# A change to a kernel

A Trainium2 kernel in raw Bass. Each change is traced through the code before it is run; then its result is given, and at the end why.

## The inputs

From the reference program:

~~~python
D_MODEL = 1024
BATCH = 1
SEQ = 256
DEPTH = 1
HEAD_DIM = 64
BRANCH_WIDTH = D_MODEL // 2
N_BRANCH = 3
CONV_WIDTH = BRANCH_WIDTH
CONV_K = 3
FOX_HEADS = BRANCH_WIDTH // HEAD_DIM
SWA_HEADS = BRANCH_WIDTH // HEAD_DIM
SWA_KV_HEADS = 2
SWA_GROUP = SWA_HEADS // SWA_KV_HEADS
WINDOW = 128
BLOCK = 128
N_BUCKETS = 32
MAX_DISTANCE = WINDOW
MEM_LEN = 256
X_HEADS = 4
X_HEAD_DIM = D_MODEL // X_HEADS
_FF_RAW = -(-8 * D_MODEL // 3)
D_FF = -(-_FF_RAW // 256) * 256
IN_COLS = (3 * CONV_WIDTH + 3 * FOX_HEADS * HEAD_DIM + FOX_HEADS
           + (SWA_HEADS + 2 * SWA_KV_HEADS) * HEAD_DIM + N_BRANCH * D_MODEL)
RMS_EPS = 1e-6
NEG_INF = -1e30
HG_HEADS = 8
HG_KEY_DIM = 128
HG_VAL_DIM = D_MODEL // HG_HEADS
HG_KEY = HG_HEADS * HG_KEY_DIM
HG_VAL = HG_HEADS * HG_VAL_DIM
HG_CHUNK = 64
SG_GROUPS = 8
SG_GROUP_DIM = 64
SG_WIDTH = SG_GROUPS * SG_GROUP_DIM
SG_CHUNK = 128
FFN_HIDDEN = ((8 * D_MODEL // 3 + 255) // 256) * 256
PLE_DIM = 256
EPS = 1e-6
def setup_inputs(seed=0):
    out = dict(first_inputs(seed))
    for name, value in second_inputs(seed + 1).items():
        if name != "x":
            out[name + "_2"] = value
    return out
def setup_inputs(seed=0):
    import zlib
    import numpy as np
    out = dict(_drawn_inputs(seed))
    spreads = {}
    factors = {'sink': 7.578,
     'xattn_norm_g': 4.187,
     'mem_norm_g': 2.726,
     'hg_norm_2': 2.713,
     'sg_ln_g_2': 2.677,
     'sg_ln_b_2': 5.68}
    for name, (base, spread) in spreads.items():
        noise = np.random.default_rng([zlib.crc32(name.encode()), seed]).standard_normal(out[name].shape)
        drawn = base * np.exp(spread * noise) if base else spread * noise
        out[name] = jnp.asarray(drawn.astype(out[name].dtype))
    for name, factor in factors.items():
        out[name] = (out[name] * factor).astype(out[name].dtype)
    return out
~~~

## The kernel

This version passes the check below. Parts that the changes do not touch are left out, as marked.

~~~python
import numpy as np
import concourse.bass as bass
from concourse import mybir
F32 = mybir.dt.float32
F32R = mybir.dt.float32r
U8 = mybir.dt.uint8
ALU = mybir.AluOpType
ACT = mybir.ActivationFunctionType
X_AXIS = mybir.AxisListType.X
P = 128
T = 256
EPS = 1e-6
NEG = -1e30
KB = 1024
BASE = 16896
UNIT = 2048
RAW = 3
SPLIT = 3
PIECES = 11
# ... lines 20 to 25 stand in the diff
G_AT = {}
for _name, _n in G_ROWS:
    G_AT[_name] = sum(n for x, n in G_ROWS[:[g[0] for g in G_ROWS].index(_name)])
G_N = sum(n for _, n in G_ROWS)
def constants():
# ... lines 31 to 57 left out
        self.sem, self.n, self.at = nc.alloc_semaphore(name), 0, {}
        self.counted = False
    def up(self, what):
        self.n += 1
        assert self.at.get(what, self.n) == self.n, what
        self.at[what] = self.n
        return self.sem, 1
    def on(self, what):
        return self.sem, self.at[what] if self.counted else 1
# ... lines 67 to 69 left out
    def then_inc(self, *_):
        return self
# ... lines 72 to 76 left out
def build(nc, d, out):
    def at(name, shape, dt, kb):
        return nc.alloc_sbuf_tensor_at(name, shape, dt, offset=BASE + int(kb * KB))
    def pair(name, nk, kb):
        two = at(name, [P, 2, nk, T], F32R, kb)
        return two[:, 0], two[:, 1], two
    def sem(name):
        return nc.alloc_semaphore(name)
    raw = [at(f"raw{i}", [P, UNIT], F32, 8 * i) for i in range(RAW)]
    whi = [at(f"whi{i}", [P, UNIT], F32R, 24 + 8 * i) for i in range(SPLIT)]
    wlo = [at(f"wlo{i}", [P, UNIT], F32R, 48 + 8 * i) for i in range(SPLIT)]
    HA = pair("ha", 8, 72)
    GC = at("gc", [P, P], F32, 88)
    ident = at("ident", [P, P], F32, 88.5)
    ones = at("ones", [P, P], F32, 89)
# ... lines 92 to 94 left out
    Rm = at("rm", [P, T], F32, 93)
# ... lines 96 to 99 left out
    X = at("xres", [P, 8, T], F32, 96)
# ... lines 101 to 131 left out
    nsq = at("nsq", [P, 8, T], F32, 164)
    nh = at("nh", [P, 8, T], F32, 174)
# ... lines 134 to 137 left out
    PR = pair("pr", 22, 104)
    silu = [at(f"silu{i}", [P, 2, T], F32, 148 + 2 * i) for i in range(4)]
    prod = [at(f"prod{i}", [P, 2, T], F32, 156 + 2 * i) for i in range(4)]
# ... lines 141 to 164 left out
    gb = at("gb", [P, 8, T], F32, 180)
    AO = (at("ao_hi", [P, 8, T], F32R, 188), at("ao_lo", [P, 8, T], F32R, 196))
    npre = at("npre", [P, 8, T], F32, 182)
    R2 = at("r2", [P, T], F32, 206)
    h2 = at("h2", [P, 8, T], F32, 164)
# ... lines 170 to 182 stand in the diff
    fb = sc[0:16, 16:17]
    sel = sc[0:16, 40:64]
    lbc = sc[:, 100:116]
    lbm = sc[:, 116:132]
    omb = sc[:, 132:148]
# ... lines 188 to 191 left out
    banks = [nc.alloc_psum_tensor(f"ps{i}", [P, 1024], F32) for i in range(4)]
# ... lines 193 to 196 left out
    def split_sums(s):
        two = banks[s][:, :].rearrange("p (m u t) -> p m u t", u=2, t=T)
        return two[:, :, 0, :], two[:, :, 1, :]
    def wide(ap):
        return ap.rearrange("p (m t) -> p m t", t=T)
    def rows4(R, nm=4):
        return R[:, :].unsqueeze(1).broadcast_to([P, nm, T])
    def g_col(name, k):
        return GC[:, G_AT[name] + k:G_AT[name] + k + 1]
# ... lines 206 to 210 left out
    s_raw = [sem(f"ld_raw{i}") for i in range(RAW)]
    signals = []
    def signal(name):
        signals.append(Signal(nc, name))
        return signals[-1]
    unit_done, half_done = signal("pe_unit"), signal("pe_half")
    pe_turn, pe_sum, pe_score, pe_val = (signal(f"pe_{n}") for n in ("turn", "sum", "score", "value"))
    hi_done, a_split, a_evac, a_stat, a_soft, a_mix = (signal(f"act_{n}") for n in (
        "hi", "split", "evac", "stat", "soft", "mix"))
# ... lines 220 to 229 stand in the diff
    def rows_in(nk):
        return lambda r: r.rearrange("p (k n) -> p k n", k=nk)
    def cols(w, c0, n, nk_total, step=None):
        step = step or UNIT // n
        view = w.rearrange("(k p) n -> p k n", p=P)
        got = []
        for k0 in range(0, nk_total, step):
            nk = min(step, nk_total - k0)
            got.append((unit_of([(rows_in(nk), view[:, k0:k0 + nk, c0:c0 + n])], nk, n), k0, nk))
        return got
    def cols2(w, c0a, c0b, nk_total):
        view = w.rearrange("(k p) n -> p k n", p=P)
        got = ([], [])
        for k0 in range(0, nk_total, 4):
            for c, g in ((c0a, got[0]), (c0b, got[1])):
                g.append((unit_of([(rows_in(4), view[:, k0:k0 + 4, c:c + 512])], 4, 512), k0, 4))
        return list(got)
    def flat(name):
        return d[name].rearrange("a k n -> (a k) n")
# ... lines 249 to 256 left out
    for k0 in (0, 4):
        parts = []
        for kk in range(4):
# ... lines 260 to 275 left out
    U["mk0"], U["mk1"] = (cols(w_kv, 512 * i, 512, 8) for i in range(2))
    U["xq0"], U["xq1"] = (cols(flat("w_xq"), 512 * i, 512, 8) for i in range(2))
    U["mv0"], U["mv1"] = (cols(w_kv, 1024 + 512 * i, 512, 8) for i in range(2))
    U["xo0"], U["xo1"] = cols2(flat("w_xo"), 0, 512, 8)
    def ffn_units(b, gate, up, down):
        for i in range(PIECES):
# ... lines 282 to 287 stand in the diff
        U[f"ff{i}"], U[f"fb{i}"] = cols(w2, 1024 + 512 * i, 512, 8), cols(w2, 2048 + 512 * i, 512, 8)
    gate_units(0)
    U["hq0"] = cols(w2, 0, 512, 8)
    U["zv"], U["zu"] = cols(w2, 5632, 512, 8), cols(w2, 5120, 512, 8)
    for i in range(2):
        U[f"zi{i}"] = cols(w2, 3072 + 512 * i, 512, 8)
# ... lines 294 to 296 left out
    U["zg1"] = cols(w2, 4608, 512, 8)
    for i in range(2):
        U[f"gb{i}"] = cols(w2, 7168 + 512 * i, 512, 8)
    for i in range(2):
        U[f"wb{i}"] = cols(flat("w_b_2"), 512 * i, 512, 4)
# ... lines 302 to 311 stand in the diff
            return 0
        units_b = U["hq0"][0][0] + 2 <= n < U["pg0"][0][0]
# ... lines 314 to 320 stand in the diff
        return half_done.on((name, 0)) if j == 0 else whole(name)
    LEVEL = [0] + LEVELS + [128]
    def halves(ap, h):
        w = ap.rearrange("p m (b u h) -> p (m b) u h", u=2, h=h)
        return w[:, :, 0, :], w[:, :, 1, :]
    heads = [("fox", h) for h in range(8)] + [("swa", h) for h in (0, 4, 1, 5, 2, 6, 3, 7)]
    def sync(e):
        def fetch(n):
            if n >= len(units):
                return
            if n >= RAW:
                e.wait_ge(*lo_dve.on(n - RAW))
                if pool_part(n - RAW):
                    e.wait_ge(*lo_pool.on(n - RAW))
            parts, nk, ncol = units[n]
            for where, src in parts:
                e.dma_start(where(raw[n % RAW][:, 0:nk * ncol]), src).then_inc(s_raw[n % RAW], 16)
        def fetch_for(*names):
            for name in names:
                for u, _, _ in U[name]:
                    fetch(u + 2 + RAW)
# ... lines 342 to 349 left out
        for name, n in G_ROWS[2:]:
            src = d[name]
            src = src.rearrange("a b n -> (a b) n") if len(src.shape) == 3 else src
            src = src.rearrange("a (k p) -> (a k) p", p=P) if len(src.shape) == 2 else src.rearrange(
                "(k p) -> k p", p=P)
            e.dma_start(g_tm[G_AT[name]:G_AT[name] + n, :], src).then_inc(s_g, 16)
# ... lines 356 to 362 left out
        for i, (u, _, _) in enumerate(U["fq"]):
# ... lines 364 to 376 left out
        e.wait_ge(*v_split.on(("y", 15)))
# ... lines 378 to 385 left out
        def gating_loads():
            e.wait_ge(*v_split.on(("ox", 3)))
# ... lines 388 to 393 left out
        def ffn(b):
            for i in range(PIECES):
                fetch_for(f"{b}g{i}", f"{b}u{i}")
                if b == "a" and i == 0:
# ... lines 398 to 403 stand in the diff
        for k in range(2):
# ... lines 405 to 415 stand in the diff
                k0 = 4 * i + 2 * j
                e.wait_ge(*a_evac.on(("y", i, j)))
                e.dma_start(ov[:, :, k0 * P:k0 * P + T], y_tm[:, :, k0 * P:k0 * P + T]).then_inc(s_out, 16)
        e.wait_ge(s_out, 64)
    def fetch_for_pair(e, fetch, name, k):
        for i in range(2):
            fetch(U[f"{name}{i}"][k][0] + 2 + RAW)
    def tensor(e):
        def weights(n):
            parts, nk, ncol = units[n]
            _, h, l = slots(n)
            view = "p (k n) -> p k n"
            return h.rearrange(view, k=nk), l.rearrange(view, k=nk)
        def arrived(n):
            e.wait_ge(*lo_dve.on(n))
            if pool_part(n):
                e.wait_ge(*lo_pool.on(n))
        def unit(name, i, H, s, ready=None, free=None, K=8, nm=4, width=P, off=0):
            n, k0, nk = U[name][i]
            wh, wl = weights(n)
            hi_x, lo_x = H[0], H[1]
            ps = banks[s]
            if free is not None:
                e.wait_ge(*free)
            arrived(n)
            tiles = [(m, kk) for kk in range(nk) for m in range(nm)]
            if k0 + nk == K:
                tiles.sort()
            last_wait = None
            for at_, (m, kk) in enumerate(tiles):
                k = k0 + kk
                if ready is not None and ready(k) != last_wait and m == 0:
                    last_wait = ready(k)
                    e.wait_ge(*last_wait)
                for j, (a, b) in enumerate(((wh, hi_x), (wh, lo_x), (wl, hi_x))):
                    mm = e.matmul(ps[0:width, m * T:(m + 1) * T], a[:, kk, m * width:(m + 1) * width], b[:, off + k, :],
                                  start=k == 0 and j == 0 and m % 2 == 0, stop=k == K - 1 and j == 2,
                                  skip_group_check=True)
                if at_ == len(tiles) - 1:
# ... lines 455 to 478 stand in the diff
                unit(name, i, H, s, ready, free if i == 0 else None, K, **kw)
                if between is not None:
                    between(i)
        def both(names, H, ss, ready=None, frees=(None, None), between=None, K=8, **kw):
            for i in range(len(U[names[0]])):
                for g in range(2):
                    unit(names[g], i, H, ss[g], ready, frees[g] if i == 0 else None, K, **kw)
                    if between is not None:
                        between(2 * i + g)
        def unit_tm(name, i, H, s, free=None, ncol=512):
            n, k0, nk = U[name][i]
            wh, wl = weights(n)
            if free is not None:
                e.wait_ge(*free)
# ... lines 493 to 499 left out
            mm.then_inc(*unit_done.up(("unit", n)))
        def turn(name, src, s, g, free):
            if free is not None:
                e.wait_ge(*free)
            for k in range(4):
# ... lines 505 to 507 left out
                if k % 2:
                    mm.then_inc(*pe_turn.up((name, g, k // 2)))
        def rows_of(name, s, free):
            e.wait_ge(*free)
            for t_ in range(2):
                e.wait_ge(*v_stat.on(("diag", name, t_)))
                mm = e.matmul(banks[s][:, t_ * P:(t_ + 1) * P], ones[:, :], n_tm[:, 0, t_ * P:(t_ + 1) * P],
                              start=t_ == 0, stop=True, skip_group_check=True)
            mm.then_inc(*pe_sum.up(f"rows {name}"))
        def column_sums(name, buf, s, free, n, ready):
            e.wait_ge(*free)
            for k in range(n):
                if k % 2 == 0:
# ... lines 521 to 526 stand in the diff
        e.wait_ge(*v_stat.on("constants"))
        keep_busy(8)
        e.wait_ge(s_g0, 32)
        e.wait_ge(s_id, 16)
        e.transpose(banks[3][:, 512:528], g_tm[0:16, :], ident[0:16, 0:16]).then_inc(*pe_turn.up("gains a"))
# ... lines 532 to 536 left out
        n, _, _ = U["fq"][0]
        wh, wl = weights(n)
        e.wait_ge(*a_split.on(("x", 0)))
        e.wait_ge(*hi_done.on(n))
        for j, (a, b) in enumerate(((wh, HA[0]), (wh, HA[1]), (wl, HA[0]))):
            if j == 1:
                e.wait_ge(*v_split.on(("x", 0)))
# ... lines 544 to 549 left out
        mm.then_inc(*unit_done.up(("unit", n)))
# ... lines 551 to 555 left out
        e.matmul(banks[3][0:8, 0:384], relb, small[:, 0:384], start=True, stop=True).then_inc(*pe_sum.up("rel"))
# ... lines 557 to 561 left out
        e.transpose(banks[3][:, 512:512 + G_N], g_tm[0:G_N, :], ident[0:G_N, 0:G_N]).then_inc(*pe_turn.up("gains b"))
# ... lines 563 to 631 left out
        n, _, _ = U["skv"][0]
        wh, wl = weights(n)
# ... lines 634 to 672 left out
        def h_ready(name):
            return lambda k: v_split.on((name, k // 2))
# ... lines 675 to 694 left out
        def x_values(h):
# ... lines 696 to 698 left out
            if h == 2:
                e.wait_ge(*v_split.on(("ox", 0)))
# ... lines 701 to 713 left out
        e.wait_ge(*a_stat.on(("ln", "xattn")))
# ... lines 715 to 730 left out
        unit("xo0", 0, OX, 1, ox_ready, a_evac.on(("mv0", 1)))
        x_values(3)
        unit("xo1", 0, OX, 0, ox_ready, a_evac.on(("mv1", 1)))
        unit("xo0", 1, OX, 1, ox_ready)
        unit("xo1", 1, OX, 0, ox_ready)
# ... lines 736 to 743 stand in the diff
                    for g in range(8):
                        mm = e.transpose(banks[2][:, g * P:(g + 1) * P], ws[:, g, :], ident[:, :])
                    mm.then_inc(*pe_turn.up("ws"))
                if i == 0:
                    column_sums(name, nsq, sums_bank, sums_free, 2, lambda k: v_stat.on(("fold", name)))
# ... lines 749 to 755 left out
        for i in range(4):
            free = (v_evac.on("ag9"), v_evac.on("au9"), v_stat.on(("ad", 0)), v_stat.on(("ad", 1)))[i]
            piece(f"ad{i}", PR, i % 2, (lambda k: v_split.on(("prod a", k // 2))) if i == 0 else None, free, K=22)
        def mix_scores(i, n):
            h, b = LEVEL[n], n % 2
            Q_ = q if h == 0 else Qt[b]
            if h == 0:
                e.wait_ge(*v_mix.on(("q", i)))
                e.wait_ge(*v_mix.on(("k0", i)))
            else:
                e.wait_ge(*(a_mix.on(("k1", i)) if h == 1 else a_mix.on(("kup", i, n))))
                e.wait_ge(*v_mix.on(("qt", i, n)))
            for w in range(2):
                wq_ = 1 - w if h == 128 else w
                if n >= 1:
                    e.wait_ge(*mix_taken(i, n - 1, w))
                elif i == 1:
                    e.wait_ge(*mix_taken(0, 8, w))
# ... lines 774 to 776 left out
                mm.then_inc(*pe_score.up(("mix", i, n, w)))
# ... lines 778 to 830 left out
        e.wait_ge(*a_mix.on(("ln", 0, 1)))
# ... lines 832 to 837 left out
        mm.then_inc(*pe_sum.up("spatial"))
# ... lines 839 to 845 left out
        linear("ga1", HA, 1, None, v_evac.on("wb1"), lambda i: mixer(1, 9 + i))
        def ao_ready(k):
            return v_split.on(("ao", k // 4, k % 4 // 2))
        unit("wa0", 0, AO, 0, ao_ready, a_stat.on(("tanh", "ga0")))
        mixer(1, 11)
# ... lines 851 to 858 stand in the diff
            for t_ in range(2):
# ... lines 860 to 881 stand in the diff
            for j in range(2):
                k0 = 4 * i + 2 * j
                e.wait_ge(*v_stat.on(("out", i, j)))
                for t_ in range(2):
# ... lines 886 to 888 left out
                mm.then_inc(*pe_turn.up(("out", i, j)))
    def x_out(h):
        return Sb[h // 2] if h % 2 else Ob
    def mix_taken(i, n, w):
        h = LEVEL[n]
        return a_mix.on(("am", i, n, w)) if h in (0, 64, 128) else v_mix.on(("am", i, n, w))
    def scalar(e):
        def hi(n):
            if n >= len(units):
# ... lines 898 to 905 stand in the diff
                for u, _, _ in U[name]:
                    hi(u + 2)
        def tables(name):
            e.preload_act_table_set(name)
        def scaled_hi(name, H_, g, src2, gain):
            for k in range(2):
                mm = e.activation(H_[0][:, 2 * g + k, :], src2(k), ACT.Copy, scale=gain(2 * g + k))
            mm.then_inc(*a_split.up((name, g)))
        def norm_hi(name, H_, gname, s, g, js=(0, 1)):
            for j in js:
                e.wait_ge(*pe_turn.on((name, g, j)))
                scaled_hi(name, H_, 2 * g + j, lambda k: banks[s][:, (2 * j + k) * T:(2 * j + k + 1) * T],
                          lambda c: g_col(gname, c))
        def rs_tm(name, src, col):
            for t_ in range(2):
                e.activation(n_tm[:, t_, :], src[:, t_, :], ACT.Square,
                             accum_out=sc[:, col + t_:col + t_ + 1]).then_inc(*a_stat.up(("square", name, t_)))
            e.wait_ge(*a_stat.on(("square", name, 1)))
            e.activation(sc[:, col:col + 2], sc[:, col:col + 2], ACT.Ln, bias=epsc,
                         scale=1.0 / 1024).then_inc(*a_stat.up(("ln", name)))
            e.wait_ge(*a_stat.on(("ln", name)))
            e.activation(sc[:, col:col + 2], sc[:, col:col + 2], ACT.Exp, bias=zero,
                         scale=-0.5).then_inc(*a_stat.up(("rs", name)))
        def evac_tm(name, s, dst, col=None):
            e.wait_ge(*whole(name))
            for t_ in range(2):
                e.activation(dst(t_), banks[s][:, t_ * 512:t_ * 512 + 512], ACT.Copy,
                             scale=1.0 if col is None else sc[:, col + t_:col + t_ + 1]).then_inc(*a_evac.up((name, t_)))
        def squares(name, src, buf, ready, scale_of=None):
            for g in range(4):
                e.wait_ge(*ready(g))
                if scale_of is None:
                    mm = e.activation(buf[:, 2 * g:2 * g + 2, :], src[:, 2 * g:2 * g + 2, :], ACT.Square)
                else:
                    for k in (2 * g, 2 * g + 1):
                        mm = e.activation(buf[:, k, :], src[:, k, :], ACT.Square, scale=scale_of(k))
                mm.then_inc(*a_stat.up(("sq", name, g)))
        def inverse_root(name, R, src, ready, scale=1.0 / 1024, bias=epsc):
# ... lines 944 to 947 left out
        for name, n in G_ROWS[:2]:
            src = d[name].rearrange("a (k p) -> (a k) p", p=P)
# ... lines 950 to 1246 left out
        for k, (u, _, _) in enumerate(U["zu"]):
# ... lines 1248 to 1293 left out
        e.activation(BO[0][:, :, :], bo[:, :, :], ACT.Copy).then_inc(*a_split.up("bo"))
        tanh_zg(1)
        def tanh_gate(name, gi, s):
            e.wait_ge(*whole(name))
            e.activation(gi, wide(banks[s][:, :]), ACT.Tanh, bias=zero, scale=0.5).then_inc(*a_stat.up(("tanh", name)))
        for i in range(2):
            for k, (u, _, _) in enumerate(U[f"gb{i}"]):
                slot(u, 1, 1 + 2 * i + k)
            e.wait_ge(*(v_split.on("bo") if i == 0 else v_mix.on(("zg", 1))))
# ... lines 1303 to 1305 left out
        for k, (u, _, _) in enumerate(U["ga0"]):
# ... lines 1307 to 1317 left out
        hi(U["wa0"][1][0] + 2)
        hi(U["wa1"][1][0] + 2)
        for i in range(2):
            for j in range(2):
                k0 = 4 * i + 2 * j
# ... lines 1323 to 1360 stand in the diff
            for j in range(2):
                e.wait_ge(*half(f"pg{i}", j))
                e.activation(tg[i][:, 2 * j:2 * j + 2, :], banks[s][:, 512 * j:512 * j + 512], ACT.Tanh, bias=zero,
                             scale=0.5).then_inc(*a_stat.up(("tg", i, j)))
        def turn_out(i, s):
            for j in range(2):
                k0 = 4 * i + 2 * j
                e.wait_ge(*pe_turn.on(("out", i, j)))
                e.activation(y_tm[:, :, k0 * P:k0 * P + T],
                             banks[s][:, 512 * j:512 * j + 512].rearrange("p (t n) -> p t n", t=2),
                             ACT.Copy).then_inc(*a_evac.up(("y", i, j)))
# ... lines 1372 to 1375 left out
    def hi_for_pair(hi, name):
        for k in range(2):
            for i in range(2):
                hi(U[f"{name}{i}"][k][0] + 2)
    def vector(e):
        def lo(n):
            if n >= len(units):
                return
            r, h, l = slots(n)
            w = slice(pool_part(n), units[n][1] * units[n][2])
            e.wait_ge(*hi_done.on(n))
            e.tensor_tensor(l[:, w], r[:, w], h[:, w].bitcast(F32), ALU.subtract).then_inc(*lo_dve.up(n))
        def lo_for(*names):
            for name in names:
                for u, _, _ in U[name]:
                    lo(u + 2)
        def scaled_lo(name, H_, g, src2, gain):
            e.wait_ge(*a_split.on((name, g)))
            for k in range(2):
                mm = e.scalar_tensor_tensor(out=H_[1][:, 2 * g + k, :], in0=src2(k), scalar=gain(2 * g + k),
                                            in1=H_[0][:, 2 * g + k, :].bitcast(F32), op0=ALU.mult, op1=ALU.subtract)
            mm.then_inc(*v_split.up((name, g)))
        def norm_lo(name, H_, gname, s, g, js=(0, 1)):
# ... lines 1399 to 1401 left out
        def split_lo(what, hi, lo_, src, scale=1.0):
            e.wait_ge(*a_split.on(what))
            if scale == 1.0:
                e.tensor_tensor(lo_, src, hi.bitcast(F32), ALU.subtract).then_inc(*v_split.up(what))
            else:
                e.scalar_tensor_tensor(out=lo_, in0=src, scalar=scale, in1=hi.bitcast(F32), op0=ALU.mult,
                                       op1=ALU.subtract).then_inc(*v_split.up(what))
# ... lines 1409 to 1416 left out
        def evac(name, s, dst, R, scale=None, mark=True):
# ... lines 1418 to 1428 left out
            e.tensor_tensor(buf[:, 0:2, :], buf[:, 0:2, :], buf[:, 2:4, :], ALU.add).then_inc(*v_stat.up(("fold", name)))
# ... lines 1430 to 1603 left out
        def add_half(name, linear, s, i, gain, bias_ready=None):
# ... lines 1605 to 1697 left out
        e.tensor_tensor(gg, GC[:, G_AT["final_norm_g"]:G_AT["final_norm_g"] + 8],
                        GC[:, G_AT["norm_mix_pre_2"]:G_AT["norm_mix_pre_2"] + 8], ALU.mult).then_inc(*v_stat.up("gg"))
        e.wait_ge(*v_stat.on("gg"))
        def fold_in(g):
            for name, buf in (("final", nsq), ("pre", npre)):
                e.wait_ge(*a_stat.on(("sq", name, g)))
                if g >= 2:
                    e.wait_ge(*v_stat.on(("fold", name, g - 1)))
                e.tensor_tensor(buf[:, 0:2, :], buf[:, 0:2, :], buf[:, 2 * g:2 * g + 2, :], ALU.add).then_inc(
                    *v_stat.up(("folded", name) if g == 3 else ("fold", name, g)))
# ... lines 1708 to 1765 left out
                e.tensor_tensor(Kt[0][:, :, :], kf[:, :, :], kb[:, :, :], ALU.add).then_inc(*v_mix.up(("k0", i)))
# ... lines 1767 to 1861 left out
        e.wait_ge(*pe_sum.on("spatial"))
# ... lines 1863 to 1868 left out
        e.wait_ge(*a_evac.on("zu"))
# ... lines 1870 to 1882 left out
        for i in range(2):
            name, gi = f"wb{i}", gb[:, 4 * i:4 * i + 4, :]
            slot(U[name][0][0], 1, 5 + i)
            e.wait_ge(*whole(name))
# ... lines 1887 to 1889 left out
        for k, (u, _, _) in enumerate(U["ga0"]):
            slot(u, 1, 7 + k)
        lo(U["ga1"][0][0] + 2)
        mix_scores(1, 8)
        lo(U["ga1"][1][0] + 2)
# ... lines 1895 to 1904 stand in the diff
            e.wait_ge(*a_stat.on(("tanh", f"ga{i}")))
            e.wait_ge(*v_evac.on(f"wb{i}"))
            for j in range(2):
                r_, k0 = slice(2 * j, 2 * j + 2), 4 * i + 2 * j
                e.wait_ge(*half(f"wa{i}", j))
                e.scalar_tensor_tensor(out=mtmp[i][:, r_, :], in0=ga[:, k0:k0 + 2, :], scalar=1.0,
                                       in1=wide(banks[i][:, 512 * j:512 * j + 512]), op0=ALU.add,
                                       op1=ALU.mult).then_inc(*v_evac.up(("wa", i, j)))
                e.wait_ge(*v_evac.on(("wa", i, j)))
# ... lines 1914 to 1945 stand in the diff
                k0 = 4 * i + 2 * j
                g_ = tg[i][:, 2 * j:2 * j + 2, :]
                e.wait_ge(*a_stat.on(("tg", i, j)))
                e.wait_ge(*a_evac.on(("pp", i)))
                e.scalar_tensor_tensor(out=g_, in0=g_, scalar=1.0, in1=pp[:, k0:k0 + 2, :], op0=ALU.add,
                                       op1=ALU.mult).then_inc(*v_stat.up(("gated", i, j)))
                e.wait_ge(*v_stat.on(("gated", i, j)))
                e.tensor_tensor(X[:, k0:k0 + 2, :], X[:, k0:k0 + 2, :], g_, ALU.add).then_inc(*v_stat.up(("out", i, j)))
    def lo_for_pair(lo, name):
        for k in range(2):
            for i in range(2):
                lo(U[f"{name}{i}"][k][0] + 2)
    def gpsimd(e):
        def lo(n):
            c = pool_part(n) if n < len(units) else 0
            if c:
                r, h, l = slots(n)
                e.wait_ge(*hi_done.on(n))
                e.tensor_tensor(l[:, 0:c], r[:, 0:c], h[:, 0:c].bitcast(F32), ALU.subtract).then_inc(*lo_pool.up(n))
# ... lines 1965 to 1969 left out
        def mixer(i, n):
# ... lines 1971 to 1974 left out
            if n == 1:
                e.wait_ge(*a_mix.on(("log k", i, 1)))
                e.wait_ge(*v_mix.on(("in ready", i)))
# ... lines 1978 to 1985 left out
        for i, steps in enumerate(((("zv", 1), ("zu", 0), ("zu", 1), ("zi0", 0), ("zi0", 1), ("zi1", 0), ("zi1", 1)),
                                   (("gb0", 0), ("gb0", 1), ("gb1", 0), ("gb1", 1), ("wb0", 0), ("wb1", 0), ("ga0", 0)))):
            for n, (name, k) in enumerate(steps):
                before = U[name][k][0] + 1
# ... lines 1990 to 1999 left out
    with nc.Block() as block:
        @block.sync
        def _(e):
            sync(e)
        @block.tensor
        def _(e):
# ... lines 2006 to 2036 left out
~~~

## The check

Each version is built for the chip and then run in the instruction-level simulator with its race detector on. The run must end, and the outputs must be finite and agree with the reference within bounds. A version can fail by a data race, a semaphore race, a deadlock, NaN or inf, wrong values, a read of memory that it has not written, or a refusal by the build. The simulator fills memory that was never written with NaN and refuses most reads of bytes that still belong to an earlier tile. The race detector takes semaphore waits and drains, with what follows from them, as order. Queue order serves between TensorE's matmuls and transposes, except in the row-tile case below; on another engine it does not order a compute instruction's write after an earlier compute instruction's read, whatever the distance. It also counts as data races, when nothing orders them, two engines on one PSUM bank and 32-partition quadrant, reads included; two matmuls from different row tiles of one tiling mode into one bank and quadrant; and two Pool instructions in which different Q7 cores both read or both write the same 16 partitions, the cores being counted from each operand's start partition. A wait on an engine's compute instruction covers its earlier compute instructions. Most reads of SBUF or PSUM bytes last written under another tensor's name are refused, padding included.

## Change 1, to the kernel above

~~~diff
--- before.py
+++ after.py
@@ -20,6 +20,7 @@
 POOL_A = 0.3
 POOL_B = 0.33
 LEVELS = [1, 2, 4, 8, 16, 32, 64]
+ROW_BLOCKS = [(0, 1), (1, 1), (2, 2), (4, 2), (6, 2)]
 G_ROWS = [("mem_norm_g", 8), ("mix_norm_g", 8), ("xattn_norm_g", 8), ("ffn_norm_g", 8), ("final_norm_g", 8),
           ("norm_mix_pre_2", 8), ("norm_mix_post_2", 8), ("norm_ffn_pre_2", 8), ("norm_ffn_post_2", 8),
           ("hg_norm_2", 8), ("conv_w", 12), ("lb_gamma_fwd_2", 8), ("lb_gamma_bwd_2", 8)]
@@ -170,13 +171,14 @@
     ho = at("ho", [P, 4, T], F32, 140)
     hs = at("hs", [P, 4, T], F32, 144)
     hr = at("hr", [P, 4, T], F32, 148)
-    ML = (at("ml_hi", [P, 8, T], F32R, 104), at("ml_lo", [P, 8, T], F32R, 112))
+    ML = pair("ml", 8, 104)
     mtmp = [at(f"mtmp{i}", [P, 4, T], F32, 128 + 4 * i) for i in range(2)]
     mix = at("mix", [P, 8, T], F32, 182)
     p_tm = at("p_tm", [P, 2, 256], F32, 120)
     PL = (at("pl_hi", [P, 2, T], F32R, 192), at("pl_lo", [P, 2, T], F32R, 194))
     tg = [at(f"tg{i}", [P, 4, T], F32, 148 + 4 * i) for i in range(2)]
     pp = at("pp", [P, 8, T], F32, 196)
+    ple_hi, ple_lo = at("ple_hi", [P, 1024], F32R, 148), at("ple_lo", [P, 1024], F32R, 152)
     y_tm = at("y_tm", [P, 2, 1024], F32, 104)
     relb = sc[0:32, 32:40]
     sinkc = sc[:, 8:16]
@@ -220,10 +222,11 @@
     lo_dve, v_split, v_evac, v_stat, v_soft, v_mix = (signal(f"dve_{n}") for n in (
         "lo", "split", "evac", "stat", "soft", "mix"))
     lo_pool, p_mix = signal("pool_lo"), signal("pool_mix")
-    units, U, loaded, fills = [], {}, [], [0] * RAW
+    units, U, loaded, fills, ring = [], {}, [], [0] * RAW, []
     def unit_of(parts, nk, ncol):
         n = len(units)
         units.append((parts, nk, ncol))
+        ring.append(n)
         fills[n % RAW] += 16 * len(parts)
         loaded.append((s_raw[n % RAW], fills[n % RAW]))
         return n
@@ -282,6 +285,11 @@
             U[f"{b}g{i}"], U[f"{b}u{i}"] = (cols(flat(w), 256 * i, 256, 8) for w in (gate, up))
         for i in range(4):
             U[f"{b}d{i}"] = cols(flat(down), 256 * i, 256, 22)
+            if b == "b" and i == 1:
+                ple_unit(1)
+    def ple_unit(i):
+        U[f"ple{i}"] = cols(flat("w_ple_2"), 512 * i, 512, 2)
+        ring.remove(U[f"ple{i}"][0][0])
     ffn_units("a", "w_ffn_gate", "w_ffn_up", "w_ffn_down")
     w2 = flat("w_in_2")
     def gate_units(i):
@@ -302,10 +310,11 @@
     for i in range(2):
         U[f"ga{i}"] = cols(w2, 6144 + 512 * i, 512, 8)
     U["wa0"], U["wa1"] = cols2(flat("w_a_2"), 0, 512, 8)
-    U["wo0"], U["wo1"] = cols2(flat("w_out_2"), 0, 512, 8)
-    U["ple0"] = cols(flat("w_ple_2"), 0, 512, 2)
+    for i in range(4):
+        U[f"wo{i}"] = cols(flat("w_out_2"), 256 * i, 256, 8)
+        if i == 1:
+            ple_unit(0)
     ffn_units("b", "w_gate_2", "w_up_2", "w_down_2")
-    U["ple1"] = cols(flat("w_ple_2"), 512, 512, 2)
     U["pg0"], U["pg1"] = (cols(flat("w_ple_gate_2"), 512 * i, 512, 8) for i in range(2))
     def pool_part(n):
         if n < 2:
@@ -314,7 +323,10 @@
         return int(units[n][1] * units[n][2] * (POOL_B if units_b else POOL_A)) // 64 * 64
     def slots(n):
         size = units[n][1] * units[n][2]
-        return raw[n % RAW][:, 0:size], whi[n % SPLIT][:, 0:size], wlo[n % SPLIT][:, 0:size]
+        if n not in ring:
+            return raw[n % RAW][:, 0:size], ple_hi[:, :], ple_lo[:, :]
+        s = ring.index(n) % SPLIT
+        return raw[n % RAW][:, 0:size], whi[s][:, 0:size], wlo[s][:, 0:size]
     def whole(name):
         return unit_done.on(("unit", U[name][-1][0]))
     def half(name, j):
@@ -398,6 +410,8 @@
                     gating_loads()
             for i in range(4):
                 fetch_for(f"{b}d{i}")
+                if b == "b" and i == 1:
+                    fetch_for("ple1")
         ffn("a")
         fetch_for("ff0", "fb0", "hq0", "zv", "zu", "zi0", "zi1", "zg0", "hq1")
         fetch_for("ff1", "fb1", "zg1", "gb0", "gb1", "wb0", "wb1", "ga0", "ga1")
@@ -405,11 +419,9 @@
             fetch_for_pair(e, fetch, "wa", k)
         e.wait_ge(*v_split.on(("ao", 1, 1)))
         e.dma_start(p_tm[:, :, :], d["p_2"].rearrange("a b (t p) n -> p (a b t) n", p=P)).then_inc(s_p, 16)
-        for k in range(2):
-            fetch_for_pair(e, fetch, "wo", k)
-        fetch_for("ple0")
+        fetch_for("wo0", "wo1", "ple0", "wo2", "wo3")
         ffn("b")
-        fetch_for("ple1", "pg0", "pg1")
+        fetch_for("pg0", "pg1")
         ov = out.rearrange("a (t p) n -> p (a t) n", p=P)
         for i in range(2):
             for j in range(2):
@@ -455,24 +467,28 @@
                     mm.then_inc(*unit_done.up(("unit", n)))
                 elif k == K - 1 and m == 1:
                     mm.then_inc(*half_done.up((name, 0)))
-        def piece(name, H, s, ready=None, free=None, K=8):
+        def piece(name, H, s, ready=None, free=None, K=8, last=False):
             last_wait = None
             for n, k0, nk in U[name]:
                 wh, wl = weights(n)
                 if free is not None and k0 == 0:
                     e.wait_ge(*free)
                 arrived(n)
-                for kk in range(nk):
+                tiles = [(m, kk) for kk in range(nk) for m in range(2)]
+                if last and k0 + nk == K:
+                    tiles.sort()
+                for m, kk in tiles:
                     k = k0 + kk
-                    if ready is not None and ready(k) != last_wait:
+                    if ready is not None and ready(k) != last_wait and m == 0:
                         last_wait = ready(k)
                         e.wait_ge(*last_wait)
-                    for m in range(2):
-                        c, at_ = slice(m * P, (m + 1) * P), 512 * m
-                        e.matmul(banks[s][:, at_:at_ + 512], wh[:, kk, c], H[2][:, :, k, :], start=k == 0, stop=False,
-                                 skip_group_check=True)
-                        mm = e.matmul(banks[s][:, at_ + T:at_ + 512], wl[:, kk, c], H[0][:, k, :], start=False,
-                                      stop=k == K - 1, skip_group_check=True)
+                    c, at_ = slice(m * P, (m + 1) * P), 512 * m
+                    e.matmul(banks[s][:, at_:at_ + 512], wh[:, kk, c], H[2][:, :, k, :], start=k == 0, stop=False,
+                             skip_group_check=True)
+                    mm = e.matmul(banks[s][:, at_ + T:at_ + 512], wl[:, kk, c], H[0][:, k, :], start=False,
+                                  stop=k == K - 1, skip_group_check=True)
+                    if last and m == 0 and k == K - 1:
+                        mm.then_inc(*half_done.up((name, 0)))
                 mm.then_inc(*unit_done.up(("unit", n)))
         def linear(name, H, s, ready=None, free=None, between=None, K=8, **kw):
             for i in range(len(U[name])):
@@ -521,6 +537,53 @@
                     e.wait_ge(*ready(k // 2))
                 mm = e.matmul(banks[s][:, 0:T], ones[:, :], buf[:, k, :], start=k == 0, stop=k == n - 1)
             mm.then_inc(*pe_sum.up(("sums", name)))
+        def paired(names, H, ss, ready, frees):
+            for i in range(2):
+                e.wait_ge(*frees[i])
+                arrived(U[names[i]][0][0])
+            last_wait = None
+            for k in range(8):
+                if ready(k) != last_wait:
+                    last_wait = ready(k)
+                    e.wait_ge(*last_wait)
+                for i in range(2):
+                    n, _, _ = U[names[i]][0]
+                    wh, wl = weights(n)
+                    for m in range(2):
+                        c, at_ = slice(m * P, (m + 1) * P), 512 * m
+                        e.matmul(banks[ss[i]][:, at_:at_ + 512], wh[:, k, c], H[2][:, :, k, :], start=k == 0, stop=False,
+                                 skip_group_check=True)
+                        mm = e.matmul(banks[ss[i]][:, at_ + T:at_ + 512], wl[:, k, c], H[0][:, k, :], start=False,
+                                      stop=k == 7, skip_group_check=True)
+                    if k == 7:
+                        mm.then_inc(*unit_done.up(("unit", n)))
+        def sums_and_ple(name, s, free, i, ps, ready, ple_free):
+            n, _, _ = U[f"ple{i}"][0]
+            wh, wl = weights(n)
+            def summed(k):
+                return e.matmul(banks[s][:, 0:T], ones[:, :], nsq[:, k, :], start=k == 0, stop=k == 7)
+            def part(m):
+                for k in range(2):
+                    for j, (a, b) in enumerate(((wh, PL[0]), (wh, PL[1]), (wl, PL[0]))):
+                        mm = e.matmul(banks[ps][:, m * T:(m + 1) * T], a[:, k, m * P:(m + 1) * P], b[:, k, :],
+                                      start=k == 0 and j == 0 and m % 2 == 0, stop=k == 1 and j == 2,
+                                      skip_group_check=True)
+                return mm
+            e.wait_ge(*free)
+            e.wait_ge(*v_stat.on(("folded", name)))
+            summed(0)
+            summed(1)
+            arrived(n)
+            e.wait_ge(*ready)
+            e.wait_ge(*ple_free)
+            part(0)
+            for k in (6, 7):
+                e.wait_ge(*a_stat.on(("sq", name, k)))
+                mm = summed(k)
+            mm.then_inc(*pe_sum.up(("sums", name)))
+            for m in (1, 2, 3):
+                mm = part(m)
+            mm.then_inc(*unit_done.up(("unit", n)))
         def keep_busy(n):
             for _ in range(n):
                 e.matmul(banks[3][:, 0:P], ones[:, :], ones[:, :], start=True, stop=True)
@@ -736,8 +799,11 @@
         def ffn(b, ss, ready, free_of, sums_bank, sums_free, name):
             for i in range(PIECES):
                 frees = free_of(i)
-                for j, w in enumerate("gu"):
-                    piece(f"{b}{w}{i}", HA, ss[2 * (i % 2) + j], ready if i == 0 else None, frees[j])
+                if i == 0:
+                    paired((f"{b}g0", f"{b}u0"), HA, ss, ready, frees)
+                else:
+                    for j, w in enumerate("gu"):
+                        piece(f"{b}{w}{i}", HA, ss[2 * (i % 2) + j], None, frees[j])
                 if b == "a" and i == 3:
                     e.wait_ge(s_ws, 16)
                     e.wait_ge(*v_evac.on("au2"))
@@ -851,8 +917,8 @@
         unit("wa1", 0, AO, 1, ao_ready, a_stat.on(("tanh", "ga1")))
         unit("wa0", 1, AO, 0, ao_ready)
         unit("wa1", 1, AO, 1, ao_ready)
-        both(("wo0", "wo1"), ML, (2, 3), lambda k: v_split.on(("ml", k // 4, k % 4 // 2)),
-             (mix_taken(1, 8, 0), a_mix.on(("ln", 1, 1))))
+        paired(("wo0", "wo1"), ML, (2, 3), lambda k: v_split.on(("ml", k // 4, k % 4 // 2)),
+               (mix_taken(1, 8, 0), a_mix.on(("ln", 1, 1))))
         e.wait_ge(s_p, 16)
         e.wait_ge(*v_evac.on(("wa", 0, 1)))
         for k in range(2):
@@ -860,22 +926,25 @@
                 mm = e.transpose(banks[0][:, k * T + t_ * P:k * T + t_ * P + P], p_tm[:, t_, k * P:(k + 1) * P],
                                  ident[:, :])
         mm.then_inc(*pe_turn.up("p"))
-        column_sums("post mix", nsq, 1, v_evac.on(("wa", 1, 1)), 8, lambda k: a_stat.on(("sq", "post mix", k)))
-        linear("ple0", (PL[0], PL[1]), 2, lambda k: v_split.on("p"), a_evac.on(("mix", 0, 1)), K=2)
+        piece("wo2", ML, 1, None, v_evac.on(("wa", 1, 1)))
+        piece("wo3", ML, 2, None, v_evac.on(("mix", 0)), last=True)
+        sums_and_ple("post mix", 3, v_evac.on(("mix", 1)), 0, 0, v_split.on("p"), v_split.on("p"))
         def free_b(i):
             if i == 0:
-                return a_stat.on(("ln", "post mix")), a_evac.on(("mix", 1, 1))
+                return v_evac.on(("mix", 2)), a_stat.on(("ln", "post mix"))
             if i == 1:
-                return a_evac.on(("pp", 0)), a_stat.on(("ln", "ffn2"))
+                return v_evac.on(("mix", 3, 1)), a_stat.on(("ln", "ffn2"))
             return v_evac.on(f"bg{i - 2}"), v_evac.on(f"bu{i - 2}")
-        ffn("b", (1, 3, 2, 0), h_ready("wo"), free_b, 0, v_split.on("p"), "ffn2")
+        def x_ready_at(name):
+            return lambda k: v_split.on((name, k if k < 2 else k // 2 + 1))
+        ffn("b", (1, 3, 2, 0), x_ready_at("wo"), free_b, 0, a_evac.on(("pp", 0)), "ffn2")
         for i in range(4):
             free = (v_evac.on("bg9"), v_evac.on("bu9"), v_evac.on(("down", 0)), v_evac.on(("down", 1)))[i]
-            piece(f"bd{i}", PR, (2, 0)[i % 2], (lambda k: v_split.on(("prod b", k // 2))) if i == 0 else None, free, K=22)
-        column_sums("post ffn", nsq, 1, v_evac.on("bg10"), 8, lambda k: a_stat.on(("sq", "post ffn", k)))
-        linear("ple1", (PL[0], PL[1]), 3, None, v_evac.on("bu10"), K=2)
-        linear("pg0", HA, 2, h_ready("bd"), v_evac.on(("down", 2)))
-        linear("pg1", HA, 0, None, v_evac.on(("down", 3)))
+            piece(f"bd{i}", PR, (2, 0)[i % 2], (lambda k: v_split.on(("prod b", k // 2))) if i == 0 else None, free, K=22,
+                  last=i == 3)
+        sums_and_ple("post ffn", 1, v_evac.on("bg10"), 1, 3, v_split.on("p"), v_evac.on("bu10"))
+        linear("pg0", HA, 2, x_ready_at("bd"), v_evac.on(("down", 2)))
+        linear("pg1", HA, 0, None, v_evac.on(("down", 3, 1)))
         for i in range(2):
             s = (1, 3)[i]
             e.wait_ge(*(a_stat.on(("ln", "post ffn")) if i == 0 else a_evac.on(("pp", 1))))
@@ -898,8 +967,10 @@
                 return
             r, h, _ = slots(n)
             e.wait_ge(*loaded[n])
-            if n >= SPLIT:
-                e.wait_ge(*unit_done.on(("unit", n - SPLIT)))
+            if n not in ring:
+                e.wait_ge(*(v_stat.on(("merged2", 1, 1)) if n == U["ple0"][0][0] else v_split.on(("prod b", PIECES - 1))))
+            elif ring.index(n) >= SPLIT:
+                e.wait_ge(*unit_done.on(("unit", ring[ring.index(n) - SPLIT])))
             e.activation(h, r, ACT.Copy).then_inc(*hi_done.up(n))
         def hi_for(*names):
             for name in names:
@@ -1323,38 +1394,55 @@
                 e.wait_ge(*v_stat.on(("merged2", i, j)))
                 e.activation(ML[0][:, k0:k0 + 2, :], mtmp[i][:, 2 * j:2 * j + 2, :], ACT.Copy,
                              scale=0.5).then_inc(*a_split.up(("ml", i, j)))
-        def evac_mix(name, src, s, i):
-            for j in range(2):
-                e.wait_ge(*half(src, j))
-                e.activation(mix[:, 4 * i + 2 * j:4 * i + 2 * j + 2, :], banks[s][:, 512 * j:512 * j + 512],
-                             ACT.Copy).then_inc(*a_evac.up((name, i, j)))
-        hi_for_pair(hi, "wo")
-        evac_mix("mix", "wo0", 2, 0)
-        evac_mix("mix", "wo1", 3, 1)
-        e.wait_ge(*pe_turn.on("p"))
-        e.activation(PL[0][:, :, :], wide(banks[0][:, 0:512]), ACT.Copy).then_inc(*a_split.up("p"))
-        def add_normed(name, split_name, ready, s, n, gain):
-            squares(name, mix, nsq, ready)
-            hi(n)
+        def evac_pieces(name, square_name, piece, ss, before):
+            def square(k, n=2):
+                e.wait_ge(*v_evac.on((name, k // 2) if k < 6 else (name, 3, k - 6)))
+                e.activation(nsq[:, k:k + n, :], mix[:, k:k + n, :], ACT.Square).then_inc(
+                    *a_stat.up(("sq", square_name, k if n == 1 else k // 2)))
+            for g in range(3):
+                before(g)
+                if g:
+                    square(2 * g - 2)
+                e.wait_ge(*whole(f"{piece}{g}"))
+                e.activation(mix[:, 2 * g:2 * g + 2, :], split_sums(ss[g])[1], ACT.Copy).then_inc(*a_evac.up((name, g)))
+            square(4)
+            before(3)
+            for m in range(2):
+                e.wait_ge(*(half_done.on((f"{piece}3", 0)) if m == 0 else whole(f"{piece}3")))
+                e.activation(mix[:, 6 + m, :], split_sums(ss[3])[1][:, m, :], ACT.Copy).then_inc(*a_evac.up((name, 3, m)))
+            for m in range(2):
+                square(6 + m, 1)
+        def wo_before(g):
+            if g == 0:
+                hi_for("wo0", "wo1")
+            elif g == 1:
+                hi(U["ple0"][0][0] + 2)
+                e.wait_ge(*pe_turn.on("p"))
+                e.activation(PL[0][:, :, :], wide(banks[0][:, 0:512]), ACT.Copy).then_inc(*a_split.up("p"))
+            else:
+                hi_for(f"wo{g}")
+        def bd_before(g):
+            hi_for(f"bd{g}")
+            if g == 0:
+                tables("natural_log_exp_and_others")
+            elif g == 2:
+                hi(U["ple1"][0][0] + 2)
+        def add_normed(name, split_name, s, gain):
             inverse_root(name, Rm[:, :], banks[s][:, 0:T], pe_sum.on(("sums", name)))
-            for g in range(4):
+            for g, (k, n) in enumerate(ROW_BLOCKS):
                 e.wait_ge(*v_stat.on((split_name, g)))
-                scaled_hi(split_name, HA, g, lambda k: X[:, 2 * g + k, :], gain)
+                for k_ in range(k, k + n):
+                    mm = e.activation(HA[0][:, k_, :], X[:, k_, :], ACT.Copy, scale=gain(k_))
+                mm.then_inc(*a_split.up((split_name, g)))
         def ple(i, s):
             e.wait_ge(*whole(f"ple{i}"))
             e.activation(pp[:, 4 * i:4 * i + 4, :], banks[s][:, :], ACT.Copy, scale=0.5).then_inc(*a_evac.up(("pp", i)))
-        add_normed("post mix", "wo", lambda g: a_evac.on(("mix", g // 2, g % 2)), 1, U["ple0"][0][0] + 2,
-                   lambda c: g_col("norm_ffn_pre_2", c))
-        ple(0, 2)
-        ffn("b", "ffn2", lambda g: v_stat.on(("wo", g)), 0, (1, 3, 2, 0))
-        for g in range(4):
-            hi_for(f"bd{g}")
-            if g == 0:
-                tables("natural_log_exp_and_others")
-            e.wait_ge(*whole(f"bd{g}"))
-            e.activation(mix[:, 2 * g:2 * g + 2, :], split_sums((2, 0)[g % 2])[1], ACT.Copy).then_inc(
-                *a_evac.up(("down", g)))
-        add_normed("post ffn", "bd", lambda g: v_evac.on(("down", g)), 1, U["ple1"][0][0] + 2, lambda c: 1.0)
+        evac_pieces("mix", "post mix", "wo", (2, 3, 1, 2), wo_before)
+        add_normed("post mix", "wo", 3, lambda c: g_col("norm_ffn_pre_2", c))
+        ple(0, 0)
+        ffn("b", "ffn2", lambda g: v_stat.on(("wo", g + 1)), 0, (1, 3, 2, 0))
+        evac_pieces("down", "post ffn", "bd", (2, 0, 2, 0), bd_before)
+        add_normed("post ffn", "bd", 1, lambda c: 1.0)
         ple(1, 3)
         hi_for("pg0")
         def gate_out(i, s):
@@ -1895,10 +1983,6 @@
         lo(U["wa0"][0][0] + 2)
         mix_out(1)
         lo(U["wa1"][0][0] + 2)
-        for k in range(8):
-            mm = e.scalar_tensor_tensor(out=X[:, k, :], in0=X[:, k, :], scalar=g_col("final_norm_g", k), in1=Rm[:, :],
-                                        op0=ALU.mult, op1=ALU.mult)
-        mm.then_inc(*v_stat.up("x2"))
         lo(U["wa0"][1][0] + 2)
         lo(U["wa1"][1][0] + 2)
         for i in range(2):
@@ -1914,32 +1998,74 @@
                 e.tensor_tensor(mtmp[i][:, r_, :], mtmp[i][:, r_, :], gb[:, k0:k0 + 2, :],
                                 ALU.add).then_inc(*v_stat.up(("merged2", i, j)))
                 split_lo(("ml", i, j), ML[0][:, k0:k0 + 2, :], ML[1][:, k0:k0 + 2, :], mtmp[i][:, r_, :], 0.5)
-        lo_for_pair(lo, "wo")
-        split_lo("p", PL[0][:, :, :], PL[1][:, :, :], wide(banks[0][:, 0:512]))
-        def add_normed(name, split_name, gname, n, gain):
-            lo(n)
+        def add_pieces(name, square_name, piece, ss, before):
+            def fold_in(g):
+                e.wait_ge(*a_stat.on(("sq", square_name, g)))
+                if g == 2:
+                    e.wait_ge(*v_stat.on(("fold", square_name)))
+                e.tensor_tensor(nsq[:, 0:2, :], nsq[:, 0:2, :], nsq[:, 2 * g:2 * g + 2, :], ALU.add).then_inc(
+                    *v_stat.up(("folded" if g == 2 else "fold", square_name)))
+            for g in range(3):
+                before(g)
+                if g == 2:
+                    fold_in(1)
+                m_ = mix[:, 2 * g:2 * g + 2, :]
+                e.wait_ge(*a_evac.on((name, g)))
+                e.tensor_tensor(m_, split_sums(ss[g])[0], m_, ALU.add).then_inc(*v_evac.up((name, g)))
+            fold_in(2)
+            before(3)
+            for m in range(2):
+                m_ = mix[:, 6 + m, :]
+                e.wait_ge(*a_evac.on((name, 3, m)))
+                e.tensor_tensor(m_, split_sums(ss[3])[0][:, m, :], m_, ALU.add).then_inc(*v_evac.up((name, 3, m)))
+        def x_normed(ks):
+            for k in ks:
+                mm = e.scalar_tensor_tensor(out=X[:, k, :], in0=X[:, k, :], scalar=g_col("final_norm_g", k), in1=Rm[:, :],
+                                            op0=ALU.mult, op1=ALU.mult)
+            return mm
+        def wo_before(g):
+            if g == 0:
+                lo(U["wo0"][0][0] + 2)
+                x_normed(range(0, 4))
+                lo(U["wo1"][0][0] + 2)
+                x_normed(range(4, 8)).then_inc(*v_stat.up("x2"))
+            elif g == 1:
+                split_lo("p", PL[0][:, :, :], PL[1][:, :, :], wide(banks[0][:, 0:512]))
+                lo(U["ple0"][0][0] + 2)
+            else:
+                lo_for(f"wo{g}")
+        def bd_before(g):
+            lo_for(f"bd{g}")
+            if g == 2:
+                lo(U["ple1"][0][0] + 2)
+        def add_normed(name, split_name, gname, gain):
             e.wait_ge(*a_stat.on(("r", name)))
-            for g in range(4):
-                for k in (2 * g, 2 * g + 1):
+            def normed(g):
+                k0, n = ROW_BLOCKS[g]
+                for k in range(k0, k0 + n):
                     mm = e.scalar_tensor_tensor(out=nh[:, k, :], in0=mix[:, k, :], scalar=g_col(gname, k), in1=Rm[:, :],
                                                 op0=ALU.mult, op1=ALU.mult)
                 mm.then_inc(*v_stat.up(("nh", name, g)))
+            if name == "post mix":
+                e.wait_ge(*v_stat.on("x2"))
+            normed(0)
+            for g, (k, n) in enumerate(ROW_BLOCKS):
                 e.wait_ge(*v_stat.on(("nh", name, g)))
-                x_ = X[:, 2 * g:2 * g + 2, :]
-                e.tensor_tensor(x_, x_, nh[:, 2 * g:2 * g + 2, :], ALU.add).then_inc(*v_stat.up((split_name, g)))
-                if g:
-                    e.wait_ge(*v_stat.on((split_name, g - 1)))
-                    scaled_lo(split_name, HA, g - 1, lambda k: X[:, 2 * g - 2 + k, :], gain)
-            e.wait_ge(*v_stat.on((split_name, 3)))
-            scaled_lo(split_name, HA, 3, lambda k: X[:, 6 + k, :], gain)
-        add_normed("post mix", "wo", "norm_mix_post_2", U["ple0"][0][0] + 2, lambda c: g_col("norm_ffn_pre_2", c))
+                x_ = X[:, k:k + n, :]
+                e.tensor_tensor(x_, x_, nh[:, k:k + n, :], ALU.add).then_inc(*v_stat.up((split_name, g)))
+                if g + 1 < len(ROW_BLOCKS):
+                    normed(g + 1)
+                e.wait_ge(*v_stat.on((split_name, g)))
+                e.wait_ge(*a_split.on((split_name, g)))
+                for k_ in range(k, k + n):
+                    mm = e.scalar_tensor_tensor(out=HA[1][:, k_, :], in0=X[:, k_, :], scalar=gain(k_),
+                                                in1=HA[0][:, k_, :].bitcast(F32), op0=ALU.mult, op1=ALU.subtract)
+                mm.then_inc(*v_split.up((split_name, g)))
+        add_pieces("mix", "post mix", "wo", (2, 3, 1, 2), wo_before)
+        add_normed("post mix", "wo", "norm_mix_post_2", lambda c: g_col("norm_ffn_pre_2", c))
         ffn("b", "ffn2", (1, 3, 2, 0))
-        for g in range(4):
-            lo_for(f"bd{g}")
-            m_ = mix[:, 2 * g:2 * g + 2, :]
-            e.wait_ge(*a_evac.on(("down", g)))
-            e.tensor_tensor(m_, split_sums((2, 0)[g % 2])[0], m_, ALU.add).then_inc(*v_evac.up(("down", g)))
-        add_normed("post ffn", "bd", "norm_ffn_post_2", U["ple1"][0][0] + 2, lambda c: 1.0)
+        add_pieces("down", "post ffn", "bd", (2, 0, 2, 0), bd_before)
+        add_normed("post ffn", "bd", "norm_ffn_post_2", lambda c: 1.0)
         lo_for("pg0")
         for i in range(2):
             for j in range(2):
~~~

### Trace

1. The hunks in order.
- `ROW_BLOCKS`: five row blocks over X and HA.
- Layout: `ML` becomes `pair("ml", 8, 104)`. `ple_hi` and `ple_lo` are added at 148 and 152 KiB.
- `ring`: list of units that take whi/wlo slots. `ple_unit` removes its unit from it. `ple1` is created after `bd1`, `ple0` after `wo1`. `wo` becomes four 256-wide units.
- `slots`: whi/wlo by `ring.index(n) % SPLIT`, raw still by `n % RAW`.
- sync: fetch order for wo, ple, bd.
- tensor: `piece(last=)`, `paired`, `sums_and_ple`, new bank frees.
- scalar: the wait in `hi`, `evac_pieces`, `wo_before`, `bd_before`, `add_normed`.
- vector: `x_normed` is moved later. `add_pieces`, matching `*_before`, and `add_normed` by blocks.

2. Layout. `pair("ml", 8, 104)` is 2*8*256*4 = 16384 bytes, 104 to 120 KiB, the same bytes as the two old tensors. `ple_hi` is 1024*4 = 4 KiB at 148 and `ple_lo` is at 152. Both lie over `silu0..3` and `tg`. Does ple1's write meet silu readers? Its `hi` waits on `v_split.on(("prod b", PIECES - 1))`, after DVE has used the last silu. `tg` is written after `ple(1, 3)` has waited for `whole("ple1")`. These overlaps close.

3. Unit numbers for wo. `cols` at n = 256 has step 2048/256 = 8, so each wo is one unit. With wa at w..w+3, set a = w+4: wo0=a, wo1=a+1, ple0=a+2, wo2=a+3, wo3=a+4, bg0=a+5, bu0=a+6. ACT calls: the wa tail gives a and a+1; `hi_for("wo0", "wo1")` gives a+2 and a+3; `hi(U["ple0"][0][0] + 2)` gives a+4; `hi_for("wo2")` gives a+5; `hi_for("wo3")` gives a+6. The order ascends without a gap. DVE's `wo_before` gives the same numbers. Ring waits: wo2 waits for w+3, wo3 for wo0, bg0 for wo1, bu0 for wo2. All of those units run earlier on PE.

4. `paired`, wo. Banks 2 and 3 are freed by the two mix waits, and `arrived` covers both units. `at_` of 0 and 512 puts each m in its own 2 KiB bank, with `start` only on the first wide matmul. The `wl` product lands in the upper 256 columns, so the sum is the two halves, as `split_sums` reads it. For `ffn("a")`, `e.wait_ge(*frees[i])` needs non-None frees; that call's lines are left out and nothing is guessed.

5. wo2 goes to bank 1 after `("wa", 1, 1)` and wo3 to bank 2 after `("mix", 0)`. With `last=True` the tiles sort by m, so `half_done` fires on k=7, m=0 while m=1 goes on in another 2 KiB bank. ACT reads only `[:, 0, :]` at that point. DVE adds only after `a_evac.on((name, 3, m))`. No PSUM overlap is found.

6. Sums. nsq rows 0:2 hold k = 0..5 after folds 1 and 2; rows 6 and 7 are added by `summed(6)` and `summed(7)`. The keys `("sq", name, 6)` and 7 match `square(6 + m, 1)`. The total has all eight rows. The `ple0` parts use bank 0; m=0 and m=2 carry `start`, m=1 and m=3 write columns whose bits those cleared, which fits the zero region in the Trainium skill's PSUM page.

7. Could ACT rewrite Rm under the late `x_normed`? `inverse_root` waits for the PE sum, PE waits for `("folded", name)`, and that DVE instruction follows `x_normed`. A wait on a compute instruction covers its engine's earlier compute instructions, so it closes. `x_ready_at` maps k=0..7 to 0,1,2,2,3,3,4,4, equal to `ROW_BLOCKS`. `("wo", g + 1)` for squares of pairs is right as well.

8. FFN b frees: bank 1 after `("mix", 2)`, bank 3 after the `ln`, bank 2 after `("mix", 3, 1)`, bank 0 after `("ln", "ffn2")`, whose sums waited for `("pp", 0)`. These close.

9. Unit numbers for bd. `cols(flat(down), 256 * i, 256, 22)` with step 8 gives k0 = 0, 8, 16, three units each. Let b be the first of bd0: bd0 = b..b+2, bd1 = b+3..b+5, ple1 = b+6, bd2 = b+7..b+9, bd3 = b+10..b+12, pg0 from b+13. The ring around them is ..., b+4, b+5, b+7, b+8, b+9, b+10, b+11, ...

10. ACT calls through `bd_before`, where each `hi_for` runs `hi(u + 2)`:
- `hi_for("bd0")`: b+2, b+3, b+4.
- `hi_for("bd1")`: b+5, b+6 (ple1), b+7.
- g=2: first `hi_for(f"bd{g}")`: b+9, b+10, b+11. Only then `hi(U["ple1"][0][0] + 2)`: b+8.

The question is whether b+8 can come after b+11, unlike the wo case, where the ple call precedes `hi_for("wo2")`.

11. Test of that order on ACT. `hi(b+9)` waits for the load and for `unit_done` of b+5, which bd1 provides. `hi(b+10)` waits for b+7, which was converted under g=1 and can run on PE into bank 2 after `("down", 0)`. `hi(b+11)` has two waits:
- `e.wait_ge(*loaded[n])`: sync's `fetch(b+11)` first does `e.wait_ge(*lo_dve.on(n - RAW))`, n - RAW = b+8. DVE's `lo(b+8)` waits for `hi_done` of b+8.
- `unit_done.on(("unit", ring[ring.index(n) - SPLIT]))`: three back in the ring from b+11 is b+8. PE's `arrived(b+8)` waits for `lo_dve` of b+8, which needs the same `hi_done`.

12. Who gives `hi_done` for b+8? Only `hi(U["ple1"][0][0] + 2)`, standing on ACT behind `hi(b+11)`. ACT's queue is strict FIFO in the Trainium skill's TensorE page, so a blocked wait is not passed. DVE has the same order: `lo_for("bd2")` calls b+9, b+10, b+11 before `lo(b+8)`, so it blocks at b+11 too. Could b+8 come from another printed call? `hi_for("bd1")` ends at b+7 and `hi_for("bd3")` begins at b+12. No. ACT waits for a load and a matmul that both need an ACT instruction later in its own queue: a cycle independent of timing.

13. The rest: `gate_out` and the ple1 frees come after this point and are never reached. pg units come through `hi_for("bd3")` and pg0's own calls, in ascending order.

14. Weighing. No data race or wrong bank turned up in the printed lines before bd2; the unseen frees of `ffn("a")` stay a small doubt. The cycle at `hi(b+11)` is certain on every schedule. The forecast is that ACT, DVE, PE and sync stop in the down projection of the second FFN, a deadlock.

Verdict before the run: it deadlocks (chance of passing: 3 in 100).

### Result

The version deadlocked.

~~~text
DeadlockException: Deadlock detected!
simulate(): machine quiescent with 18 timeline(s) still parked — deadlock:
  core 0 I-10006: parked on SemWait { wait: SyncWait { sync_type: semaphore, id: 123, ant_name: Some("ld_raw1"), wait_mode: sem_ge_imm, wait_value: Some(1008), wait_reg: None }, receive_overhead_ns: 4 }
  core 0 I-11691: parked on SemWait { wait: SyncWait { sync_type: semaphore, id: 131, ant_name: Some("act_hi"), wait_mode: sem_ge_imm, wait_value: Some(166), wait_reg: None }, receive_overhead_ns: 7 }
  core 0 I-12175: parked on SemWait { wait: SyncWait { sync_type: semaphore, id: 131, ant_name: Some("act_hi"), wait_mode: sem_ge_imm, wait_value: Some(167), wait_reg: None }, receive_overhead_ns: 35 }
[cut]
~~~

## Trying a fix

Steps 10 to 12 found it. The parked waits, on `ld_raw1` and on `act_hi` for 166 and 167, fit b+11's load, b+11's conversion and b+8's conversion. Both `bd_before` functions must convert b+8 before `bd2`'s calls; the message is cut.

~~~diff
--- before.py
+++ after.py
@@ -1423,9 +1423,9 @@
                 hi_for(f"wo{g}")
         def bd_before(g):
+            if g == 2:
+                hi(U["ple1"][0][0] + 2)
             hi_for(f"bd{g}")
             if g == 0:
                 tables("natural_log_exp_and_others")
-            elif g == 2:
-                hi(U["ple1"][0][0] + 2)
         def add_normed(name, split_name, s, gain):
             inverse_root(name, Rm[:, :], banks[s][:, 0:T], pe_sum.on(("sums", name)))
@@ -2036,7 +2036,7 @@
                 lo_for(f"wo{g}")
         def bd_before(g):
-            lo_for(f"bd{g}")
             if g == 2:
                 lo(U["ple1"][0][0] + 2)
+            lo_for(f"bd{g}")
         def add_normed(name, split_name, gname, gain):
             e.wait_ge(*a_stat.on(("r", name)))
~~~

ACT and DVE now take b+7, b+8, b+9, b+10, b+11 in turn. The load of b+11 then waits for a split already issued, and its ring wait is met by `bd2` on PE. No address, bank or total changes. The risk is a fault after `bd2` that the stop hid, in the `post ffn` sums, `ple1` or the `pg` units; their printed waits and banks trace clean, so passing is likely. Chance of passing: 88 in 100.

The patched version passed the check.

The pass confirms that moving the call for b+8 removes the deadlock, and that no fault past `bd2` fails this check; on a chip it was not run. It cures, and gives up no part of the change. "must convert b+8 before `bd2`'s calls" is too strict: b+8 need only precede b+11. Tying 166 and 167 to units rests on left-out unit totals. Neither hunk was tested alone.

## Why change 1 failed

The deciding rule comes from the code's semaphores plus the Trainium skill's TensorE page: ScalarE and VectorE queues are strict FIFO, so a call behind a blocked wait cannot satisfy it. A chip would hang too (not run). Before the change, `ple1` came after the `bd` units, so the calls, each two units ahead, ran without a gap, and the call for the unit two after `ple1` came after all of them.

The trace in hindsight. Steps 10, 11 and 12 decide the case and hold: three units per `bd`, `ple1` at b+6, and b+8 three back in the ring from b+11. The doubt on `ffn("a")` in steps 4 and 14 rested on left-out lines; the patched version keeps that `paired` call and passes, which settles it for the simulator. The run showed no second fault.

To carry over. When a unit is inserted into a lookahead stream, list the unit numbers each engine's calls produce in queue order; where one call is placed after a later unit's, check whether that later unit's buffer waits need the skipped one.
